# A change to a kernel

A Trainium2 kernel in raw Bass. Each change is traced through the code before it is run; then its result is given, and at the end why.

## The inputs

From the reference program:

~~~python
D_MODEL = 1024
BATCH = 1
SEQ = 256
DEPTH = 2
CHUNK = 64
EPS = 1e-6
ROPE_BASE = 10000.0
RET_HEADS = 4
RET_DIM = 128
RET_VDIM = 128
ATT_HEADS = 8
ATT_DIM = 64
ATT_LEFT_CHUNKS = 8
REL_CLIP = 128
REL_SIZE = CHUNK - 1 + REL_CLIP + 1
SB_HEADS = 16
SB_DIM = 64
SB_BLOCK = 128
N_EXPERTS = 16
N_GROUPS = 4
TOP_K = 2
D_EXPERT = 512
N_EVEN = (DEPTH + 1) // 2
N_ODD = DEPTH // 2
RET_W = RET_HEADS * RET_DIM
RET_VW = RET_HEADS * RET_VDIM
ATT_W = ATT_HEADS * ATT_DIM
EVEN_IN = 2 * RET_W + 2 * RET_VW + 3 * ATT_W
EVEN_MIX = RET_VW + ATT_W
EVEN_SPLITS = (RET_W, 2 * RET_W, 2 * RET_W + RET_VW, 2 * RET_W + 2 * RET_VW,
               2 * RET_W + 2 * RET_VW + ATT_W, 2 * RET_W + 2 * RET_VW + 2 * ATT_W)
SB_W = SB_HEADS * SB_DIM
ODD_IN = 3 * SB_W
HEAD_DIM = 64
ROPE_DIM = HEAD_DIM // 4
ROPE_THETA = 500000.0
Q_BLOCK = 128
FOX_HEADS = D_MODEL // (2 * HEAD_DIM)
NSA_HEADS = D_MODEL // (2 * HEAD_DIM)
NSA_KV_GROUPS = 2
NSA_HPG = NSA_HEADS // NSA_KV_GROUPS
def setup_inputs(seed=0):
    out = dict(first_inputs(seed))
    for name, value in second_inputs(seed + 1).items():
        if name != "x":
            out[name + "_2"] = value
    return out
def setup_inputs(seed=0):
    import zlib
    import numpy as np
    out = dict(_drawn_inputs(seed))
    spreads = {}
    factors = {'att_q_norm_g': 8.0,
     'att_k_norm_g': 3.837,
     'ev_cmp_pos_k_2': 29.431,
     'ev_cmp_pos_v_2': 4.089,
     'od_lambda_2': 8.0,
     'od_subln_g_2': 64.0,
     'att_rel_bias': 3.241}
    for name, (base, spread) in spreads.items():
        noise = np.random.default_rng([zlib.crc32(name.encode()), seed]).standard_normal(out[name].shape)
        drawn = base * np.exp(spread * noise) if base else spread * noise
        out[name] = __import__('jax').numpy.asarray(drawn.astype(out[name].dtype))
    for name, factor in factors.items():
        out[name] = (out[name] * factor).astype(out[name].dtype)
    return out
~~~

## The kernel

This version passes the check below. Parts that the changes do not touch are left out, as marked.

~~~python
import concourse.bass as bass
from concourse import mybir
from contextlib import ExitStack
import numpy as np
F32 = mybir.dt.float32
F32R = mybir.dt.float32r
I32 = mybir.dt.int32
ALU = mybir.AluOpType
ACT = mybir.ActivationFunctionType
AX = mybir.AxisListType
S, D = 256, 1024
TB = S // 128
KD = D // 128
CHUNK = 64
RET_HEADS, RET_DIM = 4, 128
ATT_HEADS = 8
HD = 64
EXPERTS, GROUPS, PER_GROUP, D_EXP = 16, 4, 4, 512
D_FF = 2816
EVEN_IN, ODD_IN, EV_IN, OD_IN = 3584, 3072, 2848, 3072
# ... lines 21 to 26 left out
NEG = -1.0e30
EPS = 1e-6
# ... lines 29 to 35 stand in the diff
        self.sem, self.at, self.n = sem, at, 0
    def up(self):
        self.n += 1
        return self.sem, 1
    def now(self):
        return self.sem, self.at + self.n
class Plan:
    def __init__(self):
        self.tiles, self.chunks, self.turns, self.splits = [], [], {}, []
# ... lines 45 to 49 left out
    def tile(self, user="pe", split=True):
# ... lines 51 to 54 left out
            t["order"] = self.pe_tiles
# ... lines 56 to 64 left out
    def tiles_of(self, count, **kind):
        return [self.tile(**kind) for _ in range(count)]
    def chunk(self, tile, last, evac):
        if last:
            ready = ("weights_used", self.tiles[tile]["order"] + 1)
        else:
            self.halves += 1
            ready = ("chunk_ready", self.halves)
        self.evac[evac] += 1
        self.chunks.append(dict(q=len(self.chunks), tile=tile, ready=ready, evac=evac, done=self.evac[evac]))
        return len(self.chunks) - 1
    def turn(self, name, items):
        self.turns[name] = (self.n_turns, items)
        self.n_turns += items
def make_plan():
    p = Plan()
    st = {"ada": []}
    def group(name, evac, width=512):
        ts = p.tiles_of(2)
        for t in ts:
            p.tiles[t]["size"] = 4 * width
        st.setdefault(name, []).append((ts, [p.chunk(ts[1], tb == 1, evac) for tb in range(TB)]))
    def proj(name, cols, evac):
        for j in range(-(-cols // 512)):
# ... lines 89 to 95 stand in the diff
        st[f"ffn{l}"] = p.tiles_of(3 * FFN_STEPS)[0]
        p.evac["dve"] += 4
# ... lines 98 to 102 left out
    for l in range(2):
        p.turn(f"mem{l}", KD)
        st[f"kv{l}"] = []
        for _ in range(2):
            ada(1)
            st[f"kv{l}"].append([p.chunk(None, False, "act") for i in range(2)])
    p.turn("a0h1", KD)
    for j in range(7):
# ... lines 111 to 118 stand in the diff
    experts(0)
    p.turn("a1h1", KD)
    for j in range(6):
        group("odd_in", "act")
# ... lines 123 to 142 left out
def build(nc, a, out):
    plan, st = make_plan()
    tiles, chunks, turns = plan.tiles, plan.chunks, plan.turns
    ctx = ExitStack()
    with ctx:
        def sb(name, shape, dt=F32):
            return ctx.enter_context(nc.sbuf_tensor(name, shape, dt))
        def sem(name):
            return ctx.enter_context(nc.semaphore(name))
# ... lines 152 to 155 left out
        X = sb("x_state", [128, TB, D])
        NB = sb("normed", [128, TB, D])
        PR = sb("projected", [128, TB * EVEN_IN])
        QK = sb("qk_features", [128, 16, S])
# ... lines 160 to 165 left out
        MOD = sb("modulation", [128, 2, 48])
        SCL = sb("gain_times_scale", [128, 4, KD])
        ABF = sb("ada_bias_features", [128, 2, 48])
        CF = sb("c_features", [128, KD])
        AG = sb("qk_norm_gains", [128, 3])
# ... lines 171 to 174 left out
        SCR = sb("scratch", [128, 8, 384])
        ST = sb("small", [128, 320])
        VAR = sb("variance", [128, 32])
        ROOT = sb("root", [128, 32])
        RSD = sb("reciprocal_root", [128, 32])
# ... lines 180 to 183 left out
        KEY = sb("slot_key", [128, TB])
        CMB = sb("combine", [128, TB, PER_GROUP])
        FINI = sb("finisher", [128, TB])
        RC = sb("sum_reciprocals", [128, 16])
        SHIFT = sb("row_shifts", [128, 8])
        SUMS = sb("row_sums", [128, 8])
# ... lines 190 to 194 left out
        FLAG = sb("overflow_flag", [128, 2], I32)
        ident, ones = CS[:, 0:128], CS[:, 256:384]
        before = CS[:, 128:256]
        strict = CS[:, 128:512]
        upto = CS[:, 512:640]
        after = CS[:, 640:768]
# ... lines 201 to 210 left out
        bias = AUX[:, :].rearrange("p (h n) -> p h n", h=ATT_HEADS)
        HT = QK[:, 0:8, :]
        MEM_HT = [HT, PR[:, 2048:4096].rearrange("p (k n) -> p k n", k=KD)]
        MEM_WEIGHTS = [x.rearrange("p (k n) -> p k n", k=KD)
                 for x in (AUX[:, 0:2048], SCR[:, :, :].rearrange("p a n -> p (a n)")[:, 0:2048], QK[:, 8:16, :].rearrange("p a b -> p (a b)"), PR[:, 5120:7168])]
        EARLY = QK[:, 8:11, :].rearrange("p a b -> p (a b)")[:, 0:640]
        chunk_mask = EARLY[:, 0:384]
        cos_a = EARLY[:, 384:512].rearrange("p (t n) -> p t n", t=TB)
        sin_a = EARLY[:, 512:640].rearrange("p (t n) -> p t n", t=TB)
        HH, HL = [PARTS[:, 2048 * i:2048 * (i + 1)].rearrange("p (k n) -> p k n", k=KD) for i in range(2)]
        ACC = [GB[:, 2, 512 * i:512 * (i + 1)] for i in range(2)]
        FIRST_ACC = [PR[:, 4096:4608], PR[:, 4608:5120]]
# ... lines 223 to 228 stand in the diff
        high_ready, split_ready = sem("weights_high_ready"), sem("weights_split")
        features_high, features_split = sem("features_high_ready"), sem("features_split")
        feature_turned, ffn_rows = sem("feature_transposed"), sem("ffn_rows_ready")
        weights_used = sem("weights_used")
        chunk_ready = sem("chunk_ready")
        by_name = {"weights_used": weights_used, "chunk_ready": chunk_ready}
        copied = {"act": sem("chunk_taken_by_act"), "dve": sem("chunk_taken_by_dve")}
        ada_summed = sem("ada_summed")
        mod_ready = sem("mod_in_psum")
        mod_taken = sem("mod_taken")
# ... lines 239 to 243 left out
        consts_loaded, more_loaded, late_loaded = sem("consts_loaded"), sem("more_loaded"), sem("late_loaded")
# ... lines 245 to 247 left out
        var_ready, root_ready, normed = sem("variance_ready"), sem("root_ready"), sem("normed")
# ... lines 249 to 252 left out
        values_ready, out_high, out_split = sem("weighted_values"), sem("attention_out_high"), sem("attention_out_split")
# ... lines 254 to 262 stand in the diff
        b0_roped, b1_roped, gates_summed = sem("b0_roped"), sem("b1_roped"), sem("gates_summed")
# ... lines 264 to 291 left out
        YE = PR[:, 0:4096]
        SEL = PR[:, 4096:4352].rearrange("p (t n) -> p t n", t=TB)
# ... lines 294 to 298 left out
        def slot(n):
            return W[:, n % RING, :]
# ... lines 301 to 307 left out
            return ap[:, i * size // 2:(i + 1) * size // 2]
# ... lines 309 to 315 stand in the diff
        STICKS = 8
        STICK_SETS = 3
        minus_upto, minus_ones = SCR[:, 0, 0:128], SCR[:, 0, 128:256]
# ... lines 319 to 415 left out
        CONSTS, MORE, LATE = 16 * 3, 16 * 8, 16 * 3
        block = ctx.enter_context(nc.Block())
        @block.sync
        def _(eng):
# ... lines 420 to 436 left out
            def group(ts, w, lo, width=512):
                for i, n in enumerate(ts):
                    load(n, cols(w, lo, width, 4 * i, 4), 4)
# ... lines 440 to 457 left out
                first_split = tiles[base]["split"]
# ... lines 459 to 472 left out
                    eng.wait_ge(split_ready, 2 * (tiles[base + PASSES * PASS_TILES + SPLITS - 1]["split"] + 1))
# ... lines 474 to 490 left out
                first_split = tiles[base]["split"]
# ... lines 492 to 502 left out
            for l in range(2):
                for i, w in enumerate(("ca_wk_2", "ca_wv_2")):
# ... lines 505 to 511 stand in the diff
            stream("even_out", a["even_w_out"][0], D)
# ... lines 513 to 546 left out
        def _(eng):
# ... lines 548 to 551 left out
            def loaded(n):
                for s in w_loaded[tiles[n]["slot"]]:
                    eng.wait_ge(s, tiles[n]["loaded"])
            def split(n):
                eng.wait_ge(split_ready, 2 * (tiles[n]["split"] + 1))
# ... lines 557 to 571 left out
            def turn(name, source, parts=128):
                first, items = turns[name]
                for i in range(items):
                    x = first + i
                    if x >= 4:
                        eng.wait_ge(turn_taken[x % 2], (x - 4) // 2 + 1)
                    for tb in range(TB):
                        mm = eng.transpose(B[x % 4][:, tb * 128:(tb + 1) * 128], source(i, tb), ident)
                    mm.then_inc(*trn.up())
            def turns_taken(name):
                first, items = turns[name]
                for e in range(2):
                    eng.wait_ge(turn_taken[e], (first + items) // 2)
# ... lines 585 to 606 left out
            def by_feature(source, first=0):
                def fresh(k):
# ... lines 609 to 612 left out
            def by_pair(k):
# ... lines 614 to 621 left out
                return by_feature(of_x, first)
# ... lines 623 to 630 stand in the diff
                    for tb, q in enumerate(qs):
                        if i == 0:
                            bank_free(q)
                        wait = None if fresh is None or tb else lambda k: fresh(4 * i + k)
                        mm = products(B[4 + q % 4][:, 0:n], [(tokens(4 * i + k, tb), (wh[:, k, :], wl[:, k, :]))
                                                             for k in range(4)], start=i == 0, stop=i == 1, fresh=wait)
                        if i == 1:
# ... lines 638 to 664 stand in the diff
                eng.wait_ge(normed, normed_n[0])
                turn(name, lambda i, tb: NB[:, tb, i * 128:(i + 1) * 128])
            def attention(pairs, between=lambda t: None):
                n, u0, o0 = len(pairs.items), pairs.first, pairs.first_out
                nb = len(pairs.out_banks)
                for t in range(n + 2):
# ... lines 671 to 682 left out
                    if t >= 2:
# ... lines 684 to 693 left out
                        for jb in range(TB):
                            to = slice(128, 256) if jb and not pairs.wide else slice(0, 256)
# ... lines 696 to 844 left out
                first_split = tiles[base]["split"]
# ... lines 846 to 868 left out
            def mem_keys(l):
                qs, w = st[f"kv{l}"][0], MEM_WEIGHTS[2 * l + 0]
# ... lines 871 to 873 left out
            def mem_values(l):
                qs, w = st[f"kv{l}"][1], MEM_WEIGHTS[2 * l + 1]
# ... lines 876 to 886 left out
            modulation((2, 3))
            mem_keys(1)
            modulation((2, 3))
            mem_values(1)
# ... lines 891 to 925 stand in the diff
            turn_normed("a0h2")
            turns_taken("a0h2")
# ... lines 928 to 930 left out
            eng.wait_ge(mod_taken, 20)
            P1 = pview(ODD_IN)
            eng.wait_ge(copied["act"], chunks[st["odd_in"][-1][1][-1]]["done"])
            turn("a1qk", lambda i, tb: P1[:, tb, i * 128:(i + 1) * 128])
            turns_taken("a1qk")
            def stick_scores(t, stop):
# ... lines 937 to 939 left out
                for to, keys, asks in ((slice(0, 256), slice(0, 128), slice(0, 256)),
                                       (slice(256, 384), slice(128, 256), slice(128, 256))):
                    for e in range(2):
                        rows = slice(HD * e, HD * (e + 1))
# ... lines 944 to 1058 left out
                s0, f0 = tiles[base]["split"], FFN_STEPS * l
# ... lines 1060 to 1112 left out
        def _(eng):
# ... lines 1114 to 1123 left out
            def splits(end):
                while at_split[0] < end:
                    s = at_split[0]
                    at_split[0] += 1
                    t = tiles[plan.splits[s]]
                    for i in range(2):
                        eng.wait_ge(w_loaded[t["slot"]][i], t["loaded"])
                        if s >= SPLITS and i == 0:
                            eng.wait_ge(weights_used, tiles[plan.splits[s - SPLITS]]["order"] + 1)
                        eng.activation(half_of(high(s), i, t["size"]), half_of(slot(t["n"]), i, t["size"]), ACT.Copy)\
                           .then_inc(high_ready, 1)
# ... lines 1135 to 1139 left out
            def take_turned(name, dst, affine=None, split=False):
                first, items = turns[name]
                for i in range(items):
                    x = first + i
                    if x % 2 == 0:
                        eng.wait_ge(turned, x + 1)
                        if affine is None or affine(i) is None:
                            ins = eng.activation(dst(i), B[x % 4][:, 0:S], ACT.Copy)
                        else:
                            g, s = affine(i)
                            if s is None:
                                ins = eng.activation(dst(i), B[x % 4][:, 0:S], ACT.Copy, scale=g)
                            else:
                                ins = eng.activation(dst(i), B[x % 4][:, 0:S], ACT.Identity, scale=g, bias=s)
                        ins.then_inc(turn_taken[0], 1)
                    if split and i % 2 == 1:
                        high_features(i - 1, 2, (x + 1) // 2)
# ... lines 1157 to 1169 left out
            def take_project(name, dst, end=len(plan.splits)):
                for j, (ts, qs) in enumerate(st[name]):
                    splits(min(end, tiles[ts[1]]["split"] + 3))
                    take_chunks(qs, lambda i: dst(j, i))
# ... lines 1174 to 1180 left out
            def take_root(src, width, count):
                eng.activation(ROOT[:, 0:width], src[:, 0:width], ACT.Sqrt, scale=1.0 / count, bias=EPS_[:, :])\
                   .then_inc(root_ready, 1)
            def root(width, count):
                roots[0] += 1
                eng.wait_ge(var_ready, roots[0])
                take_root(VAR, width, count)
# ... lines 1188 to 1231 left out
                    splits(tiles[ts[1]]["split"] + 3)
# ... lines 1233 to 1379 left out
            eng.wait_ge(squares, sq[0])
# ... lines 1381 to 1388 left out
            eng.wait_ge(squares, sq[0])
# ... lines 1390 to 1393 left out
            splits(tiles[st["even_in"][0][0][0]]["split"] + 2)
# ... lines 1395 to 1415 stand in the diff
            take_turned("a0h2", feature, lambda i: (SCL[:, 1, i:i + 1], MOD[:, 0, 24 + i:25 + i]))
# ... lines 1417 to 1425 left out
            for t in range(STICKS + 3):
                if t < STICKS:
                    eng.wait_ge(stick_scored, t + 1)
                    g = stick_logs_at(t)
                    eng.activation(g, stick_banks(t), ACT.Abs).then_inc(*done.up())
                    eng.wait_ge(*done.now())
                    eng.activation(g, g, ACT.Exp, scale=-1.0).then_inc(*done.up())
# ... lines 1433 to 1478 left out
                s = tiles[st[f"caq{l}"][0]]["split"]
# ... lines 1480 to 1488 left out
                splits(tiles[st[f"caq{l}"][0]]["split"] + 5)
# ... lines 1490 to 1527 left out
                end = tiles[st[f"ffn{l}"] + 3 * FFN_STEPS - 1]["order"] + 1
# ... lines 1529 to 1547 left out
        def _(eng):
# ... lines 1549 to 1551 left out
            def settle():
                eng.wait_ge(*vec.now())
            def await_act():
                told[0] += 1
                eng.wait_ge(told_act, told[0])
            def wide(ap, *shape):
                return ap.to_broadcast(list(shape))
# ... lines 1559 to 1562 left out
            def splits(end):
                while at_split[0] < end:
                    s = at_split[0]
                    at_split[0] += 1
                    n = plan.splits[s]
                    for i in range(2):
                        eng.wait_ge(high_ready, 2 * s + i + 1)
                        low_half(s, n, i, tiles[n]["size"])
# ... lines 1571 to 1574 left out
            def take_turned(name, dst, affine=None, split=False):
                first, items = turns[name]
                for i in range(items):
                    x = first + i
                    if split and i in (3, 5, 7):
                        low_features(i - 3, 2)
                    if x % 2 == 1:
                        eng.wait_ge(turned, x + 1)
                        if affine is None or affine(i) is None:
                            ins = eng.tensor_copy(dst(i), B[x % 4][:, 0:S])
                        else:
                            g, s = affine(i)
                            if s is None:
                                ins = eng.tensor_scalar(dst(i), B[x % 4][:, 0:S], g, None, ALU.mult)
                            else:
                                ins = eng.tensor_scalar(dst(i), B[x % 4][:, 0:S], g, s, ALU.mult, ALU.add)
                        ins.then_inc(turn_taken[1], 1)
                if split:
                    for k in range(max(0, items - 2), items, 2):
                        low_features(k, 2)
            def root(width):
                roots[0] += 1
                eng.wait_ge(root_ready, roots[0])
                eng.reciprocal(RSD[:, 0:width], ROOT[:, 0:width]).then_inc(*vec.up())
                settle()
# ... lines 1600 to 1607 left out
            def project(name, end=len(plan.splits), between=lambda j: None, before=()):
                for j, (ts, _) in enumerate(st[name]):
                    if j in before:
                        ada_steps(KD)
                    splits(min(end, tiles[ts[1]]["split"] + 3))
                    between(j)
            def add_projected(name, gate):
                for j, (ts, qs) in enumerate(st[name]):
                    splits(tiles[ts[1]]["split"] + 3)
# ... lines 1617 to 1678 left out
                splits(tiles[st[name][1][0][1]]["split"] + 3)
# ... lines 1680 to 1682 left out
            def rotate(v, cos, sin, half, tmp):
                x1, x2 = v[..., 0:half], v[..., half:2 * half]
                for dst, x, f in ((tmp[0], x1, cos), (tmp[1], x2, sin), (tmp[2], x1, sin), (tmp[3], x2, cos)):
                    V(dst, x, f, ALU.mult).then_inc(*vec.up())
                settle()
                V(x1, tmp[0], tmp[1], ALU.subtract).then_inc(*vec.up())
                V(x2, tmp[2], tmp[3], ALU.add).then_inc(*vec.up())
                settle()
# ... lines 1691 to 1732 left out
            def differences(ahead):
                n = ATT_HEADS
                for t in range(n + 2):
# ... lines 1736 to 1764 left out
                    if t in ahead:
                        splits(at_split[0] + 1)
# ... lines 1767 to 1807 stand in the diff
            def route(l):
                sc, sel = ST[:, 0:32], ST[:, 32:64]
                v4 = lambda ap: ap.rearrange("p (t g j) -> p t g j", t=TB, g=GROUPS)
                await_act()
                V(sel.rearrange("p (t e) -> p t e", t=TB), sc.rearrange("p (t e) -> p t e", t=TB),
                  wide(RB[:, :].unsqueeze(1), 128, TB, EXPERTS), ALU.add).then_inc(*vec.up())
# ... lines 1814 to 1822 left out
                for tb in range(TB):
                    V(E[tb], E[tb], wide(lower44.unsqueeze(1), 128, 4, 4, 4), ALU.mult).then_inc(*vec.up())
# ... lines 1825 to 2003 left out
            for j in (1, 2, 3):
                ada_take(j, (2, 3))
            splits(tiles[st["even_in"][0][0][0]]["split"] + 2)
# ... lines 2007 to 2072 stand in the diff
            experts(0)
            norm_x()
            take_turned("a1h1", feature, lambda i: (SCL[:, 2, i:i + 1], MOD[:, 1, i:i + 1]), True)
# ... lines 2076 to 2078 left out
            eng.tensor_scalar(minus_upto, before, 1.0, None, ALU.subtract).then_inc(*vec.up())
            eng.tensor_scalar(minus_ones, ones, -1.0, None, ALU.mult).then_inc(*vec.up())
            eng.tensor_copy(stick_ident, ident).then_inc(*vec.up())
            eng.tensor_scalar(stick_mask, strict, 1.0, 2.0 ** 100, ALU.subtract, ALU.mult).then_inc(*vec.up())
            settle()
            eng.memset(FINI[:, :], 0.0).then_inc(stick_consts, 1)
# ... lines 2085 to 2240 left out
                s = tiles[st[f"caq{l}"][0]]["split"]
# ... lines 2242 to 2248 left out
                splits(tiles[st[f"caq{l}"][0]]["split"] + 5)
# ... lines 2250 to 2311 left out
            V(nb, nb, wide(RSD[:, 0:16].unsqueeze(2), 128, 16, 128), ALU.mult).then_inc(b1_mixed, 1)
# ... lines 2313 to 2317 left out
        def _(eng):
            for dst, src in ((AG[:, :], a["qk_gains"]), (GB[:, 0:2, :], a["gate_bias"][0:2].partition_broadcast(128)),
# ... lines 2320 to 2322 left out
                eng.dma_start(dst, src).then_inc(more_loaded, 16)
# ... lines 2324 to 2329 stand in the diff
            for dst, src in ((possel[0:8], a["possel"]), (possel[64:72], a["possel"]),
# ... lines 2331 to 2390 left out
    rows = [g("norm1_g")[0], g("norm2_g")[0], g("norm1_g")[1], g("norm2_g")[1]]
# ... lines 2392 to 2402 left out
    at = np.clip(np.arange(S)[:, None] - np.arange(S)[None, :], -(CHUNK - 1), 128) + CHUNK - 1
# ... lines 2404 to 2420 left out
~~~

## The check

Each version is built for the chip and then run in the instruction-level simulator with its race detector on. The run must end, and the outputs must be finite and agree with the reference within bounds. A version can fail by a data race, a semaphore race, a deadlock, NaN or inf, wrong values, a read of memory that it has not written, or a refusal by the build. The simulator fills memory that was never written with NaN and refuses most reads of bytes that still belong to an earlier tile.

## Change 1, to the kernel above

~~~diff
--- before.py
+++ after.py
@@ -29,7 +29,10 @@
 FFN_STEP = 256
 FFN_STEPS = D_FF // FFN_STEP
 PASSES = GROUPS
-ADA_EVEN, ADA_A0, ADA_ODD, ADA_A1 = 6, 6, 4, 4
+ADA_EVEN, ADA_A0, ADA_ODD, ADA_A1 = 4, 8, 4, 4
+ADA_ON_PE = (9, 10, 12, 14)
+ADA_A0_ORDER = [8, 9, 10, 12, 11, 14, 13, 15]
+EVEN_ORDER = [0, 1, 4, 5, 2, 6, 3]
 PASS_TILES = 6 * PER_GROUP
 class Count:
     def __init__(self, sem, at=0):
@@ -89,7 +92,8 @@
             group(name, evac, min(512, cols - 512 * j))
     def ada(count):
         for _ in range(count):
-            st["ada"].append(p.tiles_of(2, user="ada"))
+            kind = dict(user="pe", split=False) if len(st["ada"]) in ADA_ON_PE else dict(user="ada")
+            st["ada"].append(p.tiles_of(2, **kind))
     def experts(l):
         st[f"moe{l}"] = p.tiles_of(PASSES * PASS_TILES)[0]
     def feed_forward(l):
@@ -111,8 +115,6 @@
         group("even_in", "act")
         if j < ADA_EVEN:
             ada(1)
-    p.turn("a0ret", 8)
-    p.turn("a0att", 8)
     ada(ADA_A0)
     proj("even_out", D, "dve")
     p.turn("a0h2", KD)
@@ -223,6 +225,10 @@
         SCRF = SCR[:, :, :].rearrange("p a n -> p (a n)")
         PS = ctx.enter_context(nc.psum_tensor("banks", [128, 8, 512], F32))
         B = [PS[:, i, :] for i in range(8)]
+        ADA_ON_DVE = [j for j in range(24) if j not in ADA_ON_PE]
+        def ada_sum(j):
+            n = ADA_ON_DVE.index(j)
+            return n, FIRST_ACC[j - 2] if j in (2, 3) else ACC[n % 2]
         def pview(n):
             return PR[:, 0:TB * n].rearrange("p (t n) -> p t n", t=TB)
         w_loaded = [[sem(f"weights_loaded{i}{h}") for h in "ab"] for i in range(RING)]
@@ -254,9 +260,12 @@
         diff_scores, diff_shifted, diff_probs = sem("diff_scores"), sem("diff_shifted"), sem("diff_probs")
         diff_joined, diff_turned, diff_copied = sem("diff_joined"), sem("diff_transposed"), sem("diff_copied")
         diff_values, diff_out, diff_squares = sem("diff_values"), sem("diff_out"), sem("diff_squares")
-        a0_rotated, a0_mixed = sem("a0_rotated"), sem("a0_mixed")
+        a0_turning, a0_rotated, a0_mixed = sem("a0_rotation_products"), sem("a0_rotated"), sem("a0_mixed")
+        bias_raised, bias_ready = sem("bias_raised"), sem("bias_ready")
+        a0_squared, a0_normed = sem("a0_heads_squared"), sem("a0_heads_normed")
+        a0_turned, a0_taken = sem("a0_pairs_transposed"), sem("a0_pairs_taken")
         ret_scores, ret_decayed = sem("retention_scores"), sem("retention_decayed")
-        ret_values, ret_out = sem("retention_values"), sem("retention_out")
+        ret_values, ret_squared = sem("retention_values"), sem("retention_squared")
         stick_consts, stick_scored, stick_log = sem("stick_consts"), sem("stick_scored"), sem("stick_log1p")
         stick_logs, stick_summed, stick_probs = sem("stick_logs"), sem("stick_summed"), sem("stick_probs")
         stick_valued, stick_high, stick_split = sem("stick_valued"), sem("stick_out_high"), sem("stick_out_split")
@@ -309,7 +318,7 @@
         def pair(n, k):
             s = tiles[n]["split"]
             return [ap.rearrange("p (k n) -> p k n", k=k) for ap in (high(s), low(s))]
-        AHEAD = {"b0": (0, 1, 12), "b1": (0, 1, 8)}
+        AHEAD = {"a0": (4, 5), "b0": (0, 1, 12), "b1": (0, 1, 8)}
         PASS_ORDER = [("g", 0), ("u", 0), ("g", 1), ("u", 1), ("d", 0), ("g", 2), ("u", 2), ("d", 1),
                       ("g", 3), ("u", 3), ("d", 2), ("d", 3)]
         PLACE = {x: i for i, x in enumerate(PASS_ORDER)}
@@ -505,7 +514,7 @@
                     ada()
                     eng.dma_start(MEM_WEIGHTS[2 * l + i], cols(a[w][l], 0, 256)).then_inc(kv_loaded[2 * l + i], 16)
             for j in range(7):
-                group(st["even_in"][j][0], a["even_w_in"][0], 512 * j)
+                group(st["even_in"][j][0], a["even_w_in"][0], 512 * EVEN_ORDER[j])
                 if j < ADA_EVEN:
                     ada()
             ada(ADA_A0)
@@ -623,8 +632,10 @@
             def chunk(q, steps, fresh=None):
                 bank_free(q)
                 finish_chunk(products(B[4 + q % 4][:, 0:steps[0][1][0].shape[-1]], steps, fresh=fresh), q)
-            def group(ts, qs, n, fresh):
+            def group(ts, qs, n, fresh, halfway=None):
                 for i, t in enumerate(ts):
+                    if i and halfway is not None:
+                        halfway()
                     split(t)
                     wh, wl = [ap.rearrange("p (k n) -> p k n", k=4) for ap in
                               (high(tiles[t]["split"])[:, 0:4 * n], low(tiles[t]["split"])[:, 0:4 * n])]
@@ -638,27 +649,43 @@
                             finish_chunk(mm, q)
                     if i == 0:
                         mm.then_inc(*used.up())
-            def project(name, width=None, between=lambda j: None, fresh=None):
+            def project(name, width=None, between=lambda j: None, fresh=None, halfway=None):
                 for j, (ts, qs) in enumerate(st[name]):
-                    group(ts, qs, 512 if width is None else min(512, width - 512 * j), None if j else fresh)
+                    group(ts, qs, 512 if width is None else min(512, width - 512 * j), None if j else fresh,
+                          halfway if j == len(st[name]) - 1 else None)
                     between(j)
             ada = [0]
             def modulation(banks):
                 j = ada[0]
                 ada[0] += 1
-                t = tiles[st["ada"][j][1]]
-                eng.wait_ge(ada_summed, 2 * (t["order"] + 1))
                 if j >= len(banks):
                     eng.wait_ge(mod_taken, j - len(banks) + 1)
-                bank = B[banks[j % len(banks)]]
+                modulate(j, banks[j % len(banks)])
+            def modulate(j, bank):
+                t, acc, bank = tiles[st["ada"][j][1]], ada_sum(j)[1], B[bank]
+                eng.wait_ge(ada_summed, 2 * (t["order"] + 1))
                 if (j % 12) // 2 in (2, 5):
-                    mm = eng.matmul(bank[:, :], ones, ACC[j % 2], start=True, stop=True)
+                    mm = eng.matmul(bank[:, :], ones, acc, start=True, stop=True)
                 else:
                     for i in range(4):
-                        acc = FIRST_ACC[j - 2] if j in (2, 3) else ACC[j % 2]
                         mm = eng.matmul(bank[:, i:i + 1], acc[:, i * 128:(i + 1) * 128], ones[:, 0:1],
                                         start=True, stop=True)
                 mm.then_inc(mod_ready, 1)
+            def modulate_a0(x):
+                j, bank = ADA_A0_ORDER[x], 6 + x % 2
+                if x >= 2:
+                    eng.wait_ge(mod_taken, 4 + ADA_EVEN + x - 1)
+                if j not in ADA_ON_PE:
+                    modulate(j, bank)
+                    return
+                for i, t in enumerate(st["ada"][j]):
+                    loaded(t)
+                    w = slot(t).rearrange("p (k n) -> p k n", k=4)
+                    for k in range(4):
+                        at = 4 * i + k
+                        mm = eng.matmul(B[bank][:, :], CF[:, at:at + 1].to_broadcast([128, 128]), w[:, k, :],
+                                        start=at == 0, stop=at == KD - 1)
+                    mm.then_inc(*used.up())
             normed_n = [0]
             def turn_normed(name):
                 normed_n[0] += 1
@@ -891,35 +918,62 @@
             modulation((2, 3))
             eng.wait_ge(mod_taken, 4)
             turn_normed("a0h1")
-            project("even_in", fresh=by_pair, between=lambda j: modulation((2, 3)) if j else None)
-            eng.wait_ge(mod_taken, 4 + ADA_EVEN)
-            eng.wait_ge(more_loaded, MORE)
             P0 = pview(EVEN_IN)
-            eng.wait_ge(a0_rotated, 1)
-            turn("a0ret", lambda i, tb: P0[:, tb, i * 128:(i + 1) * 128])
-            turn("a0att", lambda i, tb: P0[:, tb, 2048 + i * 128:2176 + i * 128])
-            turns_taken("a0att")
-            for h in range(RET_HEADS):
-                if h >= 2:
-                    eng.wait_ge(ret_decayed, h - 1)
-                b, kT, qT = B[h % 2], QK[:, 4 + h, :], QK[:, h, :]
+            def turn_a0(x, at):
+                if x >= 2:
+                    eng.wait_ge(a0_taken, x - 1)
+                for i in range(2):
+                    for tb in range(TB):
+                        mm = eng.transpose(B[x % 2][:, i * S + tb * 128:i * S + (tb + 1) * 128],
+                                           P0[:, tb, at + i * 128:at + (i + 1) * 128], ident)
+                mm.then_inc(a0_turned, 1)
+            def retention_scores(h):
+                b, kT, qT = B[(2, 3, 0, 1)[h]], QK[:, 4 + h, :], QK[:, h, :]
                 eng.matmul(b[:, 0:256], kT[:, 0:128], qT, start=True, stop=True)
                 eng.matmul(b[:, 256:384], kT[:, 128:256], qT[:, 128:256], start=True, stop=True)\
                     .then_inc(ret_scores, 1)
+            def retention_values(h):
+                eng.wait_ge(ret_decayed, (1, 2, 3, 4)[h])
+                if h == 2:
+                    eng.wait_ge(ret_decayed, 4)
+                at = 256 * (h % 2)
+                b, s_, v = B[2 + h // 2], SCR[:, h, :], (lambda jb: P0[:, jb, 1024 + 128 * h:1152 + 128 * h])
+                eng.matmul(b[:, at:at + 128], s_[:, 0:128], v(0), start=True, stop=True)
+                eng.matmul(b[:, at + 128:at + 256], s_[:, 128:256], v(0), start=True, stop=False)
+                eng.matmul(b[:, at + 128:at + 256], s_[:, 256:384], v(1), start=False, stop=True).then_inc(ret_values, 1)
+            def in_even(j):
+                if 1 <= j <= ADA_EVEN:
+                    modulation((2, 3))
+                if j == 4:
+                    eng.wait_ge(a0_rotated, 1)
+                    for x in range(4):
+                        turn_a0(x, 256 * x)
+                if j == 5:
+                    eng.wait_ge(a0_normed, 1)
+                    for x in range(4):
+                        turn_a0(4 + x, 2048 + 256 * x)
+                    eng.wait_ge(mod_taken, 4 + ADA_EVEN)
+                    eng.wait_ge(a0_taken, 4)
+                    for h in range(2):
+                        retention_scores(h)
+            def in_last_group():
+                eng.wait_ge(a0_taken, 8)
+                for h in range(2, RET_HEADS):
+                    retention_scores(h)
+            project("even_in", fresh=by_pair, between=in_even, halfway=in_last_group)
             for h in range(RET_HEADS):
-                eng.wait_ge(ret_decayed, h + 1)
-                if h >= 2:
-                    eng.wait_ge(ret_out, h - 1)
-                b, s_, v = B[2 + h % 2], SCR[:, h, :], (lambda jb: P0[:, jb, 1024 + 128 * h:1152 + 128 * h])
-                eng.matmul(b[:, 0:128], s_[:, 0:128], v(0), start=True, stop=True)
-                eng.matmul(b[:, 128:256], s_[:, 128:256], v(0), start=True, stop=False)
-                eng.matmul(b[:, 128:256], s_[:, 256:384], v(1), start=False, stop=True).then_inc(ret_values, 1)
-            eng.wait_ge(ret_out, 4)
+                retention_values(h)
+            eng.wait_ge(copied["act"], chunks[st["even_in"][5][1][1]]["done"])
+            modulate_a0(0)
+            modulate_a0(1)
             eng.wait_ge(a0_mixed, 1)
             for k in range(RET_HEADS):
                 turn_feature(of_normed, k)
             features_wait(RET_HEADS)
-            attention(Pairs("a0", P0), lambda t: modulation((6, 7)))
+            def in_a0(t):
+                modulate_a0(2 + t)
+            attention(Pairs("a0", P0), in_a0)
+            ada[0] += ADA_A0
             eng.wait_ge(mod_taken, 16)
             eng.wait_ge(out_split, PAIR_OUTS["a0"])
             project("even_out")
@@ -1395,21 +1449,41 @@
             eng.wait_ge(scales_ready, 1)
             take_turned("a0h1", feature, lambda i: (SCL[:, 0, i:i + 1], MOD[:, 0, i:i + 1]), True)
             P0 = pview(EVEN_IN)
-            take_project("even_in", lambda j, tb: P0[:, tb, j * 512:(j + 1) * 512],
-                         tiles[st["even_in"][-1][0][1]]["split"] + 1)
-            root(32, HD)
-            eng.wait_ge(more_loaded, MORE)
-            take_turned("a0ret", lambda i: QK[:, i, :])
-            take_turned("a0att", lambda i: QK[:, 8 + i, :], lambda i: (AG[:, i // 4:i // 4 + 1], None))
+            end = tiles[st["even_in"][-1][0][1]]["split"] + 1
+            def take_a0(x, gain=1.0):
+                eng.wait_ge(a0_turned, x + 1)
+                eng.activation(QK[:, 2 * x:2 * x + 2, :].rearrange("p k n -> p (k n)"), B[x % 2][:, :], ACT.Copy, scale=gain)\
+                    .then_inc(a0_taken, 1)
+            for j, (ts, qs) in enumerate(st["even_in"]):
+                at = 512 * EVEN_ORDER[j]
+                splits(min(end, tiles[ts[1]]["split"] + 3))
+                if j == 4:
+                    root(32, HD)
+                for tb, q in enumerate(qs):
+                    eng.wait_ge(by_name[chunks[q]["ready"][0]], chunks[q]["ready"][1])
+                    if j in (2, 3):
+                        room = (1536, 3072)[j - 2]
+                        eng.activation(P0[:, tb, room:room + 512], B[4 + q % 4][:, :], ACT.Square).then_inc(a0_squared, 1)
+                    eng.activation(P0[:, tb, at:at + 512], B[4 + q % 4][:, :], ACT.Silu if j == 6 else ACT.Copy)\
+                        .then_inc(copied["act"], 1)
+                if j == 4:
+                    for x in range(4):
+                        take_a0(x)
+                if j == 5:
+                    eng.wait_ge(more_loaded, MORE)
+                    eng.wait_ge(bias_ready, 1)
+                    for x in range(4):
+                        take_a0(4 + x, AG[:, x // 2:x // 2 + 1])
             for h in range(RET_HEADS):
-                eng.wait_ge(ret_values, h + 1)
-                eng.activation(NB[:, :, h * 128:(h + 1) * 128], B[2 + h % 2][:, 0:256].rearrange("p (t n) -> p t n", t=TB),
-                               ACT.Copy).then_inc(ret_out, 1)
-            eng.activation(P0[:, :, 1536:2048], P0[:, :, 1536:2048], ACT.Silu).then_inc(*told.up())
-            root(8, RET_DIM)
+                eng.wait_ge(ret_values, 2 * (h // 2) + 2)
+                for tb in range(TB):
+                    at = 256 * (h % 2) + 128 * tb
+                    eng.activation(P0[:, tb, 128 * h:128 * (h + 1)], B[2 + h // 2][:, at:at + 128], ACT.Square,
+                                   accum_out=VAR[:, 4 * tb + h:4 * tb + h + 1]).then_inc(ret_squared, 1)
+            eng.wait_ge(ret_squared, TB * RET_HEADS)
+            take_root(VAR, 8, RET_DIM)
             take_features(RET_HEADS)
-            attention(Pairs("a0", P0))
-            splits(at_split[0] + 1)
+            attention(Pairs("a0", P0), AHEAD["a0"])
             take_project("even_out", None)
             norm_x(1)
             eng.wait_ge(scales_ready, 2)
@@ -1767,41 +1841,54 @@
             ada_at = [0]
             def ada_steps(count):
                 for _ in range(count):
-                    j, k = divmod(ada_at[0], KD)
-                    if j == len(st["ada"]):
+                    n, k = divmod(ada_at[0], KD)
+                    if n == len(ADA_ON_DVE):
                         return
                     ada_at[0] += 1
-                    acc, t = FIRST_ACC[j - 2] if j in (2, 3) else ACC[j % 2], tiles[st["ada"][j][k // 4]]
+                    j = ADA_ON_DVE[n]
+                    acc, t = ada_sum(j)[1], tiles[st["ada"][j][k // 4]]
                     w = slot(t["n"]).rearrange("p (k n) -> p k n", k=4)[:, k % 4]
                     if k % 2 == 0:
                         eng.wait_ge(w_loaded[t["slot"]][k % 4 // 2], t["loaded"])
                     if k == 0:
-                        if j >= 4:
-                            eng.wait_ge(mod_ready, j - 1)
+                        if n >= 4:
+                            eng.wait_ge(mod_ready, n - 1)
                         ins = eng.tensor_scalar(acc, w, CF[:, 0:1], None, ALU.mult)
                     else:
                         if k % 2 == 0:
-                            eng.wait_ge(ada_summed, 4 * j + k // 2)
+                            eng.wait_ge(ada_summed, 4 * n + k // 2)
                         else:
                             settle()
                         ins = eng.scalar_tensor_tensor(out=acc, in0=w, scalar=CF[:, k:k + 1], in1=acc, op0=ALU.mult,
                                                        op1=ALU.add)
                     ins.then_inc(*(vec.up() if k % 2 == 0 else (ada_summed, 1)))
-            def ada_take(j, banks):
+            ada_taken = [0]
+            def ada_take(j, banks, room=None):
                 l, i = j // 12, j % 12
                 if j == 16:
                     eng.wait_ge(gates_loaded, 16)
-                eng.wait_ge(mod_ready, j + 1)
-                bank = B[banks[j % len(banks)]]
+                if j in ADA_ON_PE:
+                    eng.wait_ge(weights_used, tiles[st["ada"][j][1]]["order"] + 1)
+                else:
+                    eng.wait_ge(mod_ready, ada_sum(j)[0] + 1)
+                bank, to = B[banks[j % len(banks)]], MOD[:, l, 4 * i:4 * i + 4]
+                ada_taken[0] += 1
                 if i // 2 in (2, 5):
                     g = GB[:, int(i // 2 == 5), (i % 2) * 512:(i % 2 + 1) * 512]
                     V(g, bank[:, :], g, ALU.add).then_inc(mod_taken, 1)
                 else:
-                    V(MOD[:, l, 4 * i:4 * i + 4], bank[:, 0:4], ABF[:, l, 4 * i:4 * i + 4], ALU.add)\
-                        .then_inc(mod_taken, 1)
+                    new = bank[:, 0:4]
+                    if j in ADA_ON_PE:
+                        rows = lambda ap: ap.rearrange("p (i f) -> p i f", i=4)
+                        V(rows(room), rows(bank), wide(ident.unsqueeze(1), 128, 4, 128), ALU.mult).then_inc(*vec.up())
+                        settle()
+                        eng.tensor_reduce(to, rows(room), AX.X, ALU.add).then_inc(*vec.up())
+                        settle()
+                        new = to
+                    V(to, new, ABF[:, l, 4 * i:4 * i + 4], ALU.add).then_inc(mod_taken, 1)
                 if i in (3, 9):
                     n = 2 * l + i // 6
-                    eng.wait_ge(mod_taken, j + 1)
+                    eng.wait_ge(mod_taken, ada_taken[0])
                     at = 8 + 24 * (i // 6)
                     eng.scalar_tensor_tensor(out=SCL[:, n, :], in0=MOD[:, l, at:at + 8], scalar=1.0, in1=GM[:, n, :],
                                              op0=ALU.add, op1=ALU.mult).then_inc(scales_ready, 1)
@@ -2007,66 +2094,50 @@
             eng.wait_ge(scales_ready, 1)
             take_turned("a0h1", feature, lambda i: (SCL[:, 0, i:i + 1], MOD[:, 0, i:i + 1]), True)
             eng.wait_ge(more_loaded, MORE)
+            P0 = pview(EVEN_IN)
             def in_even(j):
-                if j:
+                if 1 <= j <= ADA_EVEN:
                     ada_take(3 + j, (2, 3))
-                if j == 1:
-                    eng.wait_ge(late_loaded, LATE)
-                    V(bias, bias, bias, ALU.add).then_inc(*vec.up())
-                if j == 2:
-                    settle()
-                    V(bias, bias, bias, ALU.add).then_inc(*vec.up())
                 if j == 3:
-                    settle()
-                    eng.scalar_tensor_tensor(out=bias, in0=bias, scalar=2.0, in1=wide(chunk_mask.unsqueeze(1), 128, 8, 384),
-                                             op0=ALU.mult, op1=ALU.add).then_inc(*vec.up())
+                    eng.wait_ge(a0_squared, 4)
+                    for x, at in enumerate((1536, 3072)):
+                        for tb in range(TB):
+                            to = 16 * tb + 8 * x
+                            ins = eng.tensor_reduce(VAR[:, to:to + 8], P0[:, tb, at:at + 512].rearrange("p (h n) -> p h n", h=8),
+                                                    AX.X, ALU.add)
+                    ins.then_inc(var_ready, 1)
+                if j == 4:
+                    root(32)
+                    eng.wait_ge(copied["act"], chunks[st["even_in"][3][1][1]]["done"])
+                    for tb in range(TB):
+                        q = P0[:, tb, 2048:3072].rearrange("p (h n) -> p h n", h=16)
+                        ins = V(q, q, wide(RSD[:, 16 * tb:16 * tb + 16].unsqueeze(2), 128, 16, HD), ALU.mult)
+                    ins.then_inc(a0_normed, 1)
             project("even_in", tiles[st["even_in"][-1][0][1]]["split"] + 1, in_even, range(ADA_EVEN))
-            P0 = pview(EVEN_IN)
-            eng.wait_ge(copied["act"], chunks[st["even_in"][-1][1][-1]]["done"])
-            tmp = [NB[:, i // 2, (i % 2) * 512:(i % 2 + 1) * 512].rearrange("p (h n) -> p h n", h=8) for i in range(4)]
-            for tb in range(TB):
-                rotate(P0[:, tb, 0:1024].rearrange("p (h n) -> p h n", h=8), wide(cos_a[:, tb].unsqueeze(1), 128, 8, 64),
-                       wide(sin_a[:, tb].unsqueeze(1), 128, 8, 64), 64, tmp)
-            for tb in range(TB):
-                q = P0[:, tb, 2048:3072]
-                V(NB[:, tb, :], q, q, ALU.mult).then_inc(*vec.up())
-            settle()
-            for tb in range(TB):
-                ins = eng.tensor_reduce(VAR[:, 16 * tb:16 * tb + 16], NB[:, tb, :].rearrange("p (h n) -> p h n", h=16),
-                                        AX.X, ALU.add)
-            ins.then_inc(var_ready, 1)
-            root(32)
-            for tb in range(TB):
-                q = P0[:, tb, 2048:3072].rearrange("p (h n) -> p h n", h=16)
-                ins = V(q, q, wide(RSD[:, 16 * tb:16 * tb + 16].unsqueeze(2), 128, 16, HD), ALU.mult)
-            ins.then_inc(a0_rotated, 1)
-            take_turned("a0ret", lambda i: QK[:, i, :])
-            take_turned("a0att", lambda i: QK[:, 8 + i, :], lambda i: (AG[:, i // 4:i // 4 + 1], None))
+            eng.wait_ge(late_loaded, LATE)
             for h in range(RET_HEADS):
                 eng.wait_ge(ret_scores, h + 1)
-                V(SCR[:, h, :], B[h % 2][:, 0:384], SCR[:, h, :], ALU.mult).then_inc(ret_decayed, 1)
-            eng.wait_ge(ret_out, 4)
-            sq = NB[:, :, 512:1024]
-            ret = NB[:, :, 0:512]
-            V(sq, ret, ret, ALU.mult).then_inc(*vec.up())
-            settle()
-            eng.tensor_reduce(VAR[:, 0:8].rearrange("p (t a) -> p t a", t=TB), sq.rearrange("p t (a n) -> p t a n", n=128),
-                              AX.X, ALU.add).then_inc(var_ready, 1)
+                V(SCR[:, h, :], B[(2, 3, 0, 1)[h]][:, 0:384], SCR[:, h, :], ALU.mult).then_inc(ret_decayed, 1)
+            ada_steps(KD)
             root(8)
-            for tb in range(TB):
-                r = NB[:, tb, 0:512].rearrange("p (h n) -> p h n", h=4)
-                V(r, r, wide(RSD[:, 4 * tb:4 * tb + 4].unsqueeze(2), 128, 4, 128), ALU.mult).then_inc(*vec.up())
-            settle()
-            await_act()
-            V(ret, ret, P0[:, :, 1536:2048], ALU.mult).then_inc(a0_mixed, 1)
-            ada_steps(KD)
+            eng.wait_ge(copied["act"], chunks[st["even_in"][-1][1][-1]]["done"])
+            for h in range(RET_HEADS):
+                for tb in range(TB):
+                    at = 256 * (h % 2) + 128 * tb
+                    ins = eng.scalar_tensor_tensor(out=NB[:, tb, 128 * h:128 * (h + 1)], in0=B[2 + h // 2][:, at:at + 128],
+                                                   scalar=RSD[:, 4 * tb + h:4 * tb + h + 1],
+                                                   in1=P0[:, tb, 1536 + 128 * h:1664 + 128 * h], op0=ALU.mult, op1=ALU.mult)
+            ins.then_inc(a0_mixed, 1)
+            room = P0[:, 0, 512:1024]
+            ada_take(8, (6,))
             low_parts(RET_HEADS)
+            ada_take(9, (7,), room)
+            eng.wait_ge(bias_ready, 1)
             def in_a0(t):
-                ada_steps(min(KD, 16 * KD - ada_at[0]))
-                if t < ADA_A0:
-                    ada_take(10 + t, (6, 7))
-            attention(Pairs("a0", P0), (), in_a0)
-            splits(at_split[0] + 1)
+                ada_steps(min(5, 24 - (ada_at[0] - 9 * KD)))
+                if t >= 1:
+                    ada_take(ADA_A0_ORDER[1 + t], (6 + (1 + t) % 2,), room)
+            attention(Pairs("a0", P0), AHEAD["a0"], in_a0)
             add_projected("even_out", 0)
             norm_x()
             take_turned("a0h2", feature, lambda i: (SCL[:, 1, i:i + 1], MOD[:, 0, 24 + i:25 + i]))
@@ -2324,6 +2395,30 @@
             eng.wait_ge(copied["act"], chunks[st["kv1"][1][-1]]["done"])
             for dst, src in ((bias, a["rel_bias"]), (EARLY, a["early"]), (SCR[:, 0:RET_HEADS, :], a["decay"])):
                 eng.dma_start(dst, src).then_inc(late_loaded, 16)
+            P0 = pview(EVEN_IN)
+            eng.wait_ge(late_loaded, LATE)
+            eng.wait_ge(copied["act"], chunks[st["even_in"][1][1][1]]["done"])
+            turning = Count(a0_turning)
+            for tb in range(TB):
+                v = P0[:, tb, 0:1024].rearrange("p (h n) -> p h n", h=8)
+                x1, x2 = v[..., 0:64], v[..., 64:128]
+                cos, sin = [x[:, tb].unsqueeze(1).to_broadcast([128, 8, 64]) for x in (cos_a, sin_a)]
+                tmp = [NB[:, i // 2, (i % 2) * 512:(i % 2 + 1) * 512].rearrange("p (h n) -> p h n", h=8) for i in range(4)]
+                if tb:
+                    eng.wait_ge(*turning.now())
+                for dst, x, f in ((tmp[0], x1, cos), (tmp[1], x2, sin), (tmp[2], x1, sin), (tmp[3], x2, cos)):
+                    eng.tensor_tensor(dst, x, f, ALU.mult).then_inc(*turning.up())
+                eng.wait_ge(*turning.now())
+                eng.tensor_tensor(x1, tmp[0], tmp[1], ALU.subtract).then_inc(*turning.up())
+                eng.tensor_tensor(x2, tmp[2], tmp[3], ALU.add).then_inc(*turning.up())
+            eng.wait_ge(*turning.now())
+            eng.memset(FINI[:, :], 0.0).then_inc(a0_rotated, 1)
+            for h in range(ATT_HEADS):
+                eng.tensor_scalar(bias[:, h], bias[:, h], HD ** 0.5, None, ALU.mult).then_inc(bias_raised, 1)
+            for h in range(ATT_HEADS):
+                eng.wait_ge(bias_raised, h + 1)
+                ins = eng.tensor_tensor(bias[:, h], bias[:, h], chunk_mask, ALU.add)
+            ins.then_inc(bias_ready, 1)
             eng.wait_ge(x_ready, 4)
             eng.dma_start(GB[:, 0:2, :], a["gate_bias"][2:4].partition_broadcast(128)).then_inc(gates_loaded, 16)
             eng.wait_ge(x_ready, 8)
~~~

### Trace

1. The diff in order:
- Constants: ADA_EVEN 4, ADA_A0 8, ADA_ON_PE, two order tables. `ada()` gives j=9,10,12,14 PE tiles with `split=False`. Turns a0ret and a0att go.
- `ada_sum` maps j to accumulator n; new semaphores; AHEAD["a0"]=(4,5); weight columns follow EVEN_ORDER.
- PE: `halfway` in `group`, `modulate`, `modulate_a0` (banks 6,7), `turn_a0` (banks 0,1), retention scores in banks 2,3,0,1 and values in banks 2,3.
- ACT: squares into P0 rooms 1536 and 3072, `take_a0`, Silu at j=6, squares with `accum_out` into VAR.
- DVE: `ada_steps` by n, diagonal extraction in `ada_take`, variance and norm inside even_in, fused mix into NB.
- Pool: rotation through NB, bias scaling and mask, FINI memset.

2. Ada counts. 4+4+8+4+4=24 as before. ADA_ON_DVE is 0..8,11,13,15,16..23, so j=8,11,13,15 are n=8,9,10,11. DVE raises `ada_summed` four times per n, so j=11 must ask for 4*9+4=40. `2 * (t["order"] + 1)` gives 40 if order counts only ada tiles (19 here); the assignment is left out, but the old formula needs that same meaning. ACC[n % 2] is reused after `mod_ready` n-1, which is n-2's matmul. Counts agree.

3. PE-side ada. The tiles were made in order 9,10,12,14, between even_in and even_out, and ADA_A0_ORDER uses them in that order with one `used.up()` per tile, so `order + 1` is met. `CF[:, at:at+1].to_broadcast` makes every output row equal to c·W, accumulated over eight matmuls with start only at 0. For j=10 (a gate) the whole bank is wanted. For 9,12,14 the bank times `ident`, reduced over 128, leaves column p of each block on partition p: shape [128,4], the MOD layout. The room P0[:,0,512:1024] was last read by the transposes, ordered before DVE by `ret_scores`. SCL for j=9 needs j=8, taken just before; for j=15 it needs 14, also earlier.

4. Do banks 6 and 7 still hold even_in chunks? Eight kv chunks precede, so group 5 is q=18,19 (banks 6,7) and group 6 is q=20,21 (banks 4,5). PE waits for `chunks[st["even_in"][5][1][1]]["done"]`, which frees 6 and 7. The bank used by `turn_feature` is left out; nothing printed puts it on 6 or 7.

5. mod_taken. x=2 waits for 4+4+1=9 (j=8 taken), x=7 for 14 (x=5 taken). DVE takes 8 and 9 first, then ORDER[1+t] for t>=1. PE runs t=0..5, so x=2..7. DVE needs t=6 for j=15, or PE's `mod_taken, 16` never comes. Does DVE make seven trips? Its loop is left out. The old PE call had no guard and issued six; the old DVE call carried `if t < ADA_A0` with ADA_A0=6, which suggests a further trip. t=6 would index ORDER[7], the last entry. This is consistent, though not shown.

6. Ada steps in a0: 5,5,5,5,4 for t=0..4. n=9 is complete at t=1, n=10 at t=3, n=11 at t=4. PE uses j=11 at t=2, 13 at t=4, 15 at t=5, each after the finishing DVE trip. n=11 starts at t=3 and needs `mod_ready` 10, from PE t=2, which needs mod_taken 11 from DVE t=1. No cycle follows.

7. Even_in, first trips. ACT copies j=0,1 to columns 0 and 512. Pool waits for group 1's second chunk, then writes NB temporaries. PE read NB for a0h1 earlier; MATMULs complete in program order, so group 1's copy covers those reads. Every product is awaited through `turning.now()`, and tb=1 waits before reusing the temporaries. The Trainium skill's GPSIMD page warns that consecutive Pool instructions are no barrier between cores; these waits supply one where data is reused, and partitions stay lane-wise.

8. Middle trips. ACT j=2,3 squares fill 1536 and 3072 for both tb, `a0_squared` 4. DVE j=3 reduces to VAR columns 16*tb+8*x and raises `var_ready`. ACT waits for it in `root(32, HD)` at j=4, so overwriting 3072 at j=5 and 1536 at j=6 is safe. DVE j=4 normalises and raises `a0_normed`; PE transposes 2048.. only after that wait.

9. Can the waits circle? PE after group 4 needs a0_rotated (Pool, from group 1) and `a0_taken`. ACT j=4 needs var_ready from DVE j=3, which needs PE's modulation after group 3. ACT does its splits before the root, and DVE its splits before `between`, so group 5 is fed. `in_last_group` needs `a0_taken` 8, from ACT j=5, which does not need group 6. It closes.

10. QK aliases. `take_a0` x=0..3 overwrites HT rows 0..7; PE's `by_pair` waited for the split features and a0_turned carries that to ACT. Rows 8..10 hold cos, sin and chunk_mask; ACT waits for `bias_ready`, raised after rotation and mask addition. Bias becomes 8*bias+mask, as the old 2*2*2 did.

11. Retention banks. Scores sit in 2,3 after mod_taken 8, and in 0,1 after a0_taken 8. Values h=0,1 enter bank 2 after ret_decayed 1 and 2; h=2 waits for 4 before bank 3. ACT reads a bank only once both its heads are done, so no PE write meets a read. By the PSUM page of the Trainium skill a later start clears bits, not data, and each accumulating pair is consecutive. DVE reads banks 2,3 after root(8), behind `ret_squared` 8; the Silu gate is covered by the last `copied` wait. `take_root` skips var_ready, and DVE dropped that increment too.

12. Sizes and heads. VAR index 4*tb+h matches the RSD scalar. The two splits at t=4,5 concern even_out tiles; ring code is left out, but the ada tiles before them are consumed by DVE t=3 or PE t=3 for small rings. `told.up` and `await_act` vanish together. Dropping a0_rotated's DVE increment leaves only Pool's memset.

13. Weighing: no printed line breaks. The riskiest access is the QK 8..10 overwrite by `take_a0(4)`, closed by `eng.wait_ge(bias_ready, 1)`. Doubt remains over the hidden DVE trip count, slot release and feature banks. The forecast is a pass, with deadlock the likeliest alternative.

Verdict before the run: it passes the check (chance of passing: 77 in 100).

### Result

The version passed the check. It also gave the right result on a Trainium2 chip.

## Why change 1 passed

A near version failed with a data race:

~~~text
PsumBankConflict: PSUM bank conflict (core 0): Activation READ(banks) and the earlier PE WRITE(banks) both use PSUM bank 2, partitions 0-31, and nothing orders them: the earlier instruction is PE instruction #520 and engine Activation is only synchronized with PE instructions through #517.
Prior Instruction I-2115 :  PE Matmult out=[dt.float32@banks_set+1408:[[4096, 128], [1, 128]]] in=[dt.float32@projected_set+4736:[[7168, 128], [1, 128]], dt.float32@scratch_set+640:[[3072, 128], [1, 128]]] start_tensor_calc=False stop_tensor_calc=True tile_size=(128, 128) tile_position=(0, 0)  update:S[retention_values]++1
[cut]
~~~

From that version to this one:

~~~diff
--- before.py
+++ after.py
@@ -1476,5 +1476,5 @@
                         take_a0(4 + x, AG[:, x // 2:x // 2 + 1])
             for h in range(RET_HEADS):
-                eng.wait_ge(ret_values, h + 1)
+                eng.wait_ge(ret_values, 2 * (h // 2) + 2)
                 for tb in range(TB):
                     at = 256 * (h % 2) + 128 * tb
~~~

The easiest break was retention's value bank. The change packs two heads into one PSUM bank: `B[2 + h // 2]` at `256 * (h % 2)`. PE issues heads 0 and 1 into bank 2 one after the other, and no wait makes head 1 hold off until ACT has read head 0. What keeps it right is ACT's `eng.wait_ge(ret_values, 2 * (h // 2) + 2)`: values 2, 2, 4, 4, so a bank is read only after both its heads are written.

The near version waited for `h + 1`. Its ACT read bank 2 at count 1, synchronized only through PE #517, so nothing ordered it after #520, which also writes bank 2. Offset 1408 is 2*512 + 256 + 128, projected 4736 is 3584 + 1152, and scratch 640 is 384 + 256: head 1's last matmul, the one that raises `ret_values`.

In the kernel before the change, `h + 1` was safe because heads alternated banks, `B[2 + h % 2]`, and PE waited for `ret_out` before reusing one.

The rule is from a skill page and the message: an engine's read and a PE write in one bank and quadrant need an order, even at disjoint columns. The near version on a chip: not run; the PSUM page predicts a collision error if the two accesses overlap in time.

The trace in hindsight. Step 11 decided it: "ACT reads a bank only once both its heads are done". It closes exactly the near version's fault, although step 13 names the QK overwrite as the riskiest access instead.

A detail of step 13 is off: `take_a0(4)` fills only QK rows 8 and 9, and `take_a0(5)`, behind the same `bias_ready` wait, fills row 10.

The recount agrees: ada waits 40 for j=11, `mod_taken` 9 to 14 inside the attention and 16 at its end, chunks 18 and 19 in banks 6 and 7, ada steps 5, 5, 5, 5, 4.

Step 5 rests on the left-out DVE attention loop, step 2 on the left-out order count, step 4 on unseen feature banks, and step 12's ring remark is a guess. The pass settles, for this build, that the trip count, the order meaning and the slot releases are sufficient.

To carry over. When a change packs two results that had separate PSUM banks into one bank, recheck each reader's semaphore count: it must cover every PE write to that bank, in a quadrant being read, issued without waiting for the reader, not only the columns being read.
